# Expert-weight outer products in `experts_down`: plain fp32 operands, four one-bank PSUM tiles, evacuation on the scalar engine

A Trainium2 kernel in raw Bass, reviewed for correctness before it was run.

## The reference

~~~python
import math
import jax
import jax.numpy as jnp
from jax import lax
import numpy as np
D_MODEL = 1024
BATCH = 1
SEQ = 1024
DEPTH = 1
CONV_WIDTH = 4
RMS_EPS = 1e-6
LRU_WIDTH = D_MODEL
LRU_HEADS = 16
LRU_HEAD_DIM = LRU_WIDTH // LRU_HEADS
LRU_C = 8.0
SSD_INNER = 2 * D_MODEL
SSD_HEAD_DIM = 64
SSD_HEADS = SSD_INNER // SSD_HEAD_DIM
SSD_GROUPS = 4
SSD_HEADS_PER_GROUP = SSD_HEADS // SSD_GROUPS
SSD_STATE = 128
SSD_CHUNK = 128
SSD_CONV_DIM = SSD_INNER + 2 * SSD_GROUPS * SSD_STATE
PEER_HEADS = 8
PEER_KEYS = 128
PEER_EXPERTS = PEER_KEYS * PEER_KEYS
PEER_TOPK = 16
PEER_QUERY_DIM = 256
PEER_HALF = PEER_QUERY_DIM // 2
PEER_TOKEN_BLOCK = 128
IN_DIM = LRU_WIDTH + SSD_INNER + SSD_CONV_DIM + SSD_HEADS + 2 * D_MODEL
kernel_name = 'hybrid_rglru_ssd_peer_block'
def rms_norm(x, w):
    xf = x.astype(jnp.float32)
    y = xf * lax.rsqrt(jnp.mean(xf * xf, axis=-1, keepdims=True) + RMS_EPS)
    return (y * w.astype(jnp.float32)).astype(x.dtype)
def causal_depthwise_conv(x, w, b):
    y = lax.conv_general_dilated(
        x, w[:, None, :], window_strides=(1,), padding=[(CONV_WIDTH - 1, 0)],
        dimension_numbers=('NWC', 'WIO', 'NWC'), feature_group_count=x.shape[-1])
    return y + b
def rg_lru(x, w_a, b_a, w_x, b_x, lam):
    bsz, seqlen, _ = x.shape
    xh = x.reshape(bsz, seqlen, LRU_HEADS, LRU_HEAD_DIM)
    r = jax.nn.sigmoid(jnp.einsum('blhi,hij->blhj', xh, w_a).reshape(bsz, seqlen, LRU_WIDTH) + b_a)
    i = jax.nn.sigmoid(jnp.einsum('blhi,hij->blhj', xh, w_x).reshape(bsz, seqlen, LRU_WIDTH) + b_x)
    log_a = -LRU_C * r.astype(jnp.float32) * jax.nn.softplus(-lam.astype(jnp.float32))
    a = jnp.exp(log_a)
    u = jnp.sqrt(-jnp.expm1(2.0 * log_a)) * (i * x).astype(jnp.float32)
    def step(h, au):
        a_t, u_t = au
        h = a_t * h + u_t
        return h, h
    h0 = jnp.zeros((bsz, LRU_WIDTH), jnp.float32)
    _, hs = lax.scan(step, h0, (jnp.swapaxes(a, 0, 1), jnp.swapaxes(u, 0, 1)))
    return jnp.swapaxes(hs, 0, 1).astype(x.dtype)
def ssd_mixer(xbc, z, dt_raw, conv_w, conv_b, dt_bias, a_log, d_skip, norm_w):
    dtype = xbc.dtype
    f32 = jnp.float32
    bsz, seqlen, _ = xbc.shape
    G, HG, P, N, Q = SSD_GROUPS, SSD_HEADS_PER_GROUP, SSD_HEAD_DIM, SSD_STATE, SSD_CHUNK
    nc = seqlen // Q
    xbc = jax.nn.silu(causal_depthwise_conv(xbc, conv_w, conv_b)).astype(f32)
    xs, bm, cm = jnp.split(xbc, [SSD_INNER, SSD_INNER + G * N], axis=-1)
    xs = xs.reshape(bsz, nc, Q, G, HG, P)
    bm = bm.reshape(bsz, nc, Q, G, N)
    cm = cm.reshape(bsz, nc, Q, G, N)
    dt = jax.nn.softplus(dt_raw.astype(f32) + dt_bias.astype(f32))
    a = -jnp.exp(a_log.astype(f32))
    da = (dt * a).reshape(bsz, nc, Q, G, HG).transpose(0, 3, 4, 1, 2)
    xdt = xs * dt.reshape(bsz, nc, Q, G, HG)[..., None]
    a_cs = jnp.cumsum(da, axis=-1)
    causal = jnp.tril(jnp.ones((Q, Q), dtype=bool))
    decay_ls = jnp.exp(jnp.where(causal, a_cs[..., :, None] - a_cs[..., None, :], -jnp.inf))
    cb = jnp.einsum('bclgn,bcsgn->bgcls', cm, bm)
    y_diag = jnp.einsum('bghcls,bcsghp->bclghp', cb[:, :, None] * decay_ls, xdt)
    decay_states = jnp.exp(a_cs[..., -1:] - a_cs).transpose(0, 3, 4, 1, 2)
    states = jnp.einsum('bclgn,bclghp->bcghpn', bm, xdt * decay_states[..., None])
    chunk_decay = jnp.exp(a_cs[..., -1])
    def step(s, inp):
        dec, st = inp
        return dec[..., None, None] * s + st, s
    s0 = jnp.zeros((bsz, G, HG, P, N), f32)
    _, prev = lax.scan(step, s0, (jnp.moveaxis(chunk_decay, -1, 0), jnp.moveaxis(states, 1, 0)))
    prev = jnp.moveaxis(prev, 0, 1)
    decay_out = jnp.exp(a_cs).transpose(0, 3, 4, 1, 2)
    y_off = jnp.einsum('bclgn,bcghpn->bclghp', cm, prev) * decay_out[..., None]
    y = y_diag + y_off + xs * d_skip.astype(f32).reshape(G, HG)[:, :, None]
    y = y.reshape(bsz, seqlen, SSD_INNER)
    yg = (y * jax.nn.silu(z.astype(f32))).reshape(bsz, seqlen, G, SSD_INNER // G)
    y = rms_norm(yg, norm_w.reshape(G, SSD_INNER // G)).reshape(bsz, seqlen, SSD_INNER)
    return y.astype(dtype)
def peer_ffn(h, w_q, sub_keys, expert_down, expert_up):
    tokens = h.reshape(-1, D_MODEL)
    nblk = tokens.shape[0] // PEER_TOKEN_BLOCK
    K = PEER_TOPK
    def block(xb):
        t = xb.shape[0]
        q = (xb @ w_q).reshape(t, PEER_HEADS, 2, PEER_HALF)
        s = jnp.einsum('thpd,hpkd->thpk', q, sub_keys).astype(jnp.float32)
        sv, si = lax.top_k(s, K)
        cand = sv[:, :, 0, :, None] + sv[:, :, 1, None, :]
        cv, ci = lax.top_k(cand.reshape(t, PEER_HEADS, K * K), K)
        i1 = jnp.take_along_axis(si[:, :, 0, :], ci // K, axis=-1)
        i2 = jnp.take_along_axis(si[:, :, 1, :], ci % K, axis=-1)
        idx = i1 * PEER_KEYS + i2
        g = jax.nn.softmax(cv, axis=-1)
        u = expert_down[idx]
        act = jax.nn.gelu(jnp.einsum('thkd,td->thk', u, xb).astype(jnp.float32), approximate=False)
        v = expert_up[idx]
        return jnp.einsum('thk,thkd->td', (g * act).astype(xb.dtype), v)
    out = lax.map(block, tokens.reshape(nblk, PEER_TOKEN_BLOCK, D_MODEL))
    return out.reshape(h.shape)
def setup_inputs(seed: int = 0):
    key = jax.random.key(seed)
    ks = jax.random.split(key, 32)
    f32 = jnp.float32
    L = DEPTH
    def nrm(k, shape, scale):
        return jax.random.normal(k, shape, f32) * scale
    def gain(k, shape):
        return 1.0 + 0.05 * jax.random.normal(k, shape, f32)
    x = nrm(ks[0], (BATCH, SEQ, D_MODEL), 1.0)
    c = nrm(ks[1], (BATCH, D_MODEL), 1.0)
    w_ada = nrm(ks[2], (L, D_MODEL, 6 * D_MODEL), 0.5 * D_MODEL ** -0.5)
    b_ada = nrm(ks[3], (L, 6 * D_MODEL), 0.01)
    norm_pre_mix = gain(ks[4], (L, D_MODEL))
    norm_post_mix = gain(ks[5], (L, D_MODEL))
    norm_pre_ffn = gain(ks[6], (L, D_MODEL))
    norm_post_ffn = gain(ks[7], (L, D_MODEL))
    w_in = nrm(ks[8], (L, D_MODEL, IN_DIM), D_MODEL ** -0.5)
    lru_conv_w = nrm(ks[9], (L, CONV_WIDTH, LRU_WIDTH), CONV_WIDTH ** -0.5)
    lru_conv_b = nrm(ks[10], (L, LRU_WIDTH), 0.01)
    lru_wa = nrm(ks[11], (L, LRU_HEADS, LRU_HEAD_DIM, LRU_HEAD_DIM), LRU_HEAD_DIM ** -0.5)
    lru_ba = nrm(ks[12], (L, LRU_WIDTH), 0.01)
    lru_wx = nrm(ks[13], (L, LRU_HEADS, LRU_HEAD_DIM, LRU_HEAD_DIM), LRU_HEAD_DIM ** -0.5)
    lru_bx = nrm(ks[14], (L, LRU_WIDTH), 0.01)
    a_pow = jax.random.uniform(ks[15], (L, LRU_WIDTH), f32, 0.9, 0.999)
    a_base = a_pow ** (1.0 / LRU_C)
    lru_lambda = jnp.log(a_base) - jnp.log1p(-a_base)
    ssd_conv_w = nrm(ks[16], (L, CONV_WIDTH, SSD_CONV_DIM), CONV_WIDTH ** -0.5)
    ssd_conv_b = nrm(ks[17], (L, SSD_CONV_DIM), 0.01)
    dt0 = jnp.exp(jax.random.uniform(ks[18], (L, SSD_HEADS), f32, math.log(1e-3), math.log(1e-1)))
    ssd_dt_bias = dt0 + jnp.log(-jnp.expm1(-dt0))
    ssd_a_log = jnp.log(jax.random.uniform(ks[19], (L, SSD_HEADS), f32, 1.0, 16.0))
    ssd_d = 1.0 + 0.1 * jax.random.normal(ks[20], (L, SSD_HEADS), f32)
    ssd_norm_w = gain(ks[21], (L, SSD_INNER))
    w_lru_out = nrm(ks[22], (L, LRU_WIDTH, D_MODEL), LRU_WIDTH ** -0.5)
    w_ssd_out = nrm(ks[23], (L, SSD_INNER, D_MODEL), SSD_INNER ** -0.5)
    w_o = nrm(ks[24], (L, D_MODEL, D_MODEL), D_MODEL ** -0.5)
    peer_wq = nrm(ks[25], (L, D_MODEL, PEER_HEADS * PEER_QUERY_DIM), D_MODEL ** -0.5)
    peer_sub_keys = nrm(ks[26], (L, PEER_HEADS, 2, PEER_KEYS, PEER_HALF), PEER_HALF ** -0.5)
    peer_down = nrm(ks[27], (L, PEER_EXPERTS, D_MODEL), D_MODEL ** -0.5)
    peer_up = nrm(ks[28], (L, PEER_EXPERTS, D_MODEL), (PEER_HEADS * PEER_TOPK) ** -0.5)
    return {
        'x': x, 'c': c, 'w_ada': w_ada, 'b_ada': b_ada,
        'norm_pre_mix': norm_pre_mix, 'norm_post_mix': norm_post_mix,
        'norm_pre_ffn': norm_pre_ffn, 'norm_post_ffn': norm_post_ffn,
        'w_in': w_in, 'lru_conv_w': lru_conv_w, 'lru_conv_b': lru_conv_b,
        'lru_wa': lru_wa, 'lru_ba': lru_ba, 'lru_wx': lru_wx, 'lru_bx': lru_bx,
        'lru_lambda': lru_lambda, 'ssd_conv_w': ssd_conv_w, 'ssd_conv_b': ssd_conv_b,
        'ssd_dt_bias': ssd_dt_bias, 'ssd_a_log': ssd_a_log, 'ssd_d': ssd_d,
        'ssd_norm_w': ssd_norm_w, 'w_lru_out': w_lru_out, 'w_ssd_out': w_ssd_out,
        'w_o': w_o, 'peer_wq': peer_wq, 'peer_sub_keys': peer_sub_keys,
        'peer_down': peer_down, 'peer_up': peer_up,
    }
def reference(x, c, w_ada, b_ada, norm_pre_mix, norm_post_mix, norm_pre_ffn, norm_post_ffn,
              w_in, lru_conv_w, lru_conv_b, lru_wa, lru_ba, lru_wx, lru_bx, lru_lambda,
              ssd_conv_w, ssd_conv_b, ssd_dt_bias, ssd_a_log, ssd_d, ssd_norm_w,
              w_lru_out, w_ssd_out, w_o, peer_wq, peer_sub_keys, peer_down, peer_up):
    o1 = LRU_WIDTH
    o2 = o1 + SSD_INNER
    o3 = o2 + SSD_CONV_DIM
    o4 = o3 + SSD_HEADS
    o5 = o4 + D_MODEL
    c_act = jax.nn.silu(c)
    for l in range(DEPTH):
        mod = c_act @ w_ada[l] + b_ada[l]
        shift1, scale1, gate1, shift2, scale2, gate2 = jnp.split(mod[:, None, :], 6, axis=-1)
        h = rms_norm(x, norm_pre_mix[l]) * (1.0 + scale1) + shift1
        proj = h @ w_in[l]
        lru_x, ssd_z, ssd_xbc, ssd_dt, gate_lru, gate_ssd = jnp.split(proj, [o1, o2, o3, o4, o5], axis=-1)
        y_lru = rg_lru(causal_depthwise_conv(lru_x, lru_conv_w[l], lru_conv_b[l]),
                       lru_wa[l], lru_ba[l], lru_wx[l], lru_bx[l], lru_lambda[l])
        y_ssd = ssd_mixer(ssd_xbc, ssd_z, ssd_dt, ssd_conv_w[l], ssd_conv_b[l],
                          ssd_dt_bias[l], ssd_a_log[l], ssd_d[l], ssd_norm_w[l])
        merged = (jax.nn.sigmoid(gate_lru) * (y_lru @ w_lru_out[l])
                  + jax.nn.sigmoid(gate_ssd) * (y_ssd @ w_ssd_out[l]))
        x = x + gate1 * rms_norm(merged @ w_o[l], norm_post_mix[l])
        h = rms_norm(x, norm_pre_ffn[l]) * (1.0 + scale2) + shift2
        y_ffn = peer_ffn(h, peer_wq[l], peer_sub_keys[l], peer_down[l], peer_up[l])
        x = x + gate2 * rms_norm(y_ffn, norm_post_ffn[l])
    return x
_drawn_inputs = setup_inputs
def setup_inputs(seed=0):
    import zlib
    import numpy as np
    out = dict(_drawn_inputs(seed))
    spreads = {}
    factors = {'norm_post_ffn': 4.136, 'lru_ba': 8.0, 'lru_bx': 5.758, 'ssd_conv_b': 4.153}
    for name, (base, spread) in spreads.items():
        noise = np.random.default_rng([zlib.crc32(name.encode()), seed]).standard_normal(out[name].shape)
        drawn = base * np.exp(spread * noise) if base else spread * noise
        out[name] = jnp.asarray(drawn.astype(out[name].dtype))
    for name, factor in factors.items():
        out[name] = (out[name] * factor).astype(out[name].dtype)
    return out
~~~

## The kernel before

This version passed the check below.

Parts that the change does not touch are left out, as marked.

~~~python
from contextlib import ExitStack
import concourse.bass as bass
from concourse import mybir
F32 = mybir.dt.float32
F32R = mybir.dt.float32r
BF16 = mybir.dt.bfloat16
U32 = mybir.dt.uint32
ALU = mybir.AluOpType
ACT = mybir.ActivationFunctionType
AX = mybir.AxisListType
P = 128
T = 1024
TB = T // P
TH = 512
D = 1024
KD = D // P
CW = 4
EPS = 1e-6
LRU_C = 8.0
SI = 2048
SH = 32
SG = 4
SHG = SH // SG
SP_ = SI // SH
XBC = SI + 2 * SG * P
COL_LRU, COL_Z, COL_XBC = 0, D, D + SI
COL_DT = COL_XBC + XBC
COL_GATE = COL_DT + SH
NEG = -30000.0
VEC = {}
# ... lines 31 to 36 left out
VEC_TILES = ((0, 128), (128, 120), (248, 24))
assert _row == 272 and VEC["ssd_norm_w"] == 248
class Machine:
# ... lines 40 to 42 left out
    def sb(self, stack, name, shape, dt=F32):
        return stack.enter_context(self.nc.sbuf_tensor(name, shape, dt))
    def ps(self, stack, name, shape, dt=F32):
        return stack.enter_context(self.nc.psum_tensor(name, shape, dt))
    def kept_sem(self, name):
        return self.stack.enter_context(self.nc.semaphore(name))
    def sem(self, name):
        self.phase_sems.append(self.nc.alloc_semaphore(name))
# ... lines 51 to 56 left out
def vectors_and_norm(m, inp, keep):
    nc = m.nc
    with ExitStack() as st:
# ... lines 60 to 100 left out
        VECS = len(VEC)
# ... lines 102 to 110 left out
        SEGS = (0, 1, 3, 4, 2, 5)
        MOD_PIECES = 2 * len(SEGS)
        FIRST = 4
        TURNS = 2 * KD
        with nc.Block() as block:
# ... lines 116 to 170 left out
            def _(dve):
# ... lines 172 to 174 left out
                dve.wait_ge(c_ready, 1)
                dve.tensor_copy(c_wide[:], c_cols[:].unsqueeze(2).to_broadcast([P, KD, P])).then_inc(c_ready, 1)
                dve.wait_ge(std_ready, 1)
                dve.reciprocal(rstd[:], std[:]).then_inc(rstd_ready, 1)
# ... lines 179 to 181 left out
                def piece(n):
                    i, half = divmod(n, 2)
                    dve.wait_ge(piece_done, n + 1)
                    if i < 4:
                        blocks = slice(half * 4, half * 4 + 4)
                        dve.wait_ge(mod_step, 2 * n)
                        dve.tensor_tensor(diag[:], ps_r[n % 4][:].rearrange("p (a b) -> p a b", b=P),
                                          ident[:].unsqueeze(1).to_broadcast([P, 4, P]), ALU.mult).then_inc(piece_out, 1)
                        dve.wait_ge(piece_out, n + 1)
                        dve.reduce_sum(mod[:, i, blocks], diag[:], axis=AX.X).then_inc(mod_step, 1)
# ... lines 192 to 195 left out
                    else:
                        if n == 8:
                            dve.wait_ge(row_vecs_loaded, 16 * 4)
                        part = gate_rows[:, i - 4, half * TH:(half + 1) * TH]
                        dve.tensor_tensor(part, ps_r[n % 4][:], part, ALU.add).then_inc(piece_out, 1)
                for n in range(FIRST):
                    piece(n)
# ... lines 203 to 213 left out
                for n in range(TURNS):
# ... lines 215 to 217 left out
                    dve.tensor_scalar(h_full[:, n % 2, :], ps_a[n % 4][:], mult1[:, n // 2:n // 2 + 1],
                                      mod[:, 0, n // 2:n // 2 + 1], ALU.mult, ALU.add).then_inc(full_ready, 1)
                    if n >= 1:
                        low(n - 1)
# ... lines 222 to 226 left out
                dve.scalar_tensor_tensor(mod[:, 3, :], mod[:, 3, :], 1.0, cols[:, nw:nw + KD],
                                         ALU.add, ALU.mult).then_inc(mult_ready, 1)
                dve.wait_ge(piece_out, MOD_PIECES)
                dve.tensor_tensor(gate_rows[:], gate_rows[:], norm_rows[:], ALU.mult).then_inc(rows_ready, 1)
            @block.tensor
            def _(pe):
                pe.wait_ge(consts_ready, 5)
                pe.wait_ge(vec_loaded, 16 * VECS)
                for t, (row, n) in enumerate(VEC_TILES):
                    if t >= 2:
                        pe.wait_ge(cols_ready, t - 1)
                    pe.transpose(ps_a[t % 2][:, 0:n], rows[0:n, t, :], ident[0:n, 0:n]).then_inc(cols_turned, 1)
                pe.wait_ge(c_ready, 2)
                def piece(n):
# ... lines 241 to 275 left out
def alone(eng, passed):
    eng.sem_inc(passed, 1)
def ahead(eng, *sems, by=1):
    for sem in sems:
        eng.sem_inc(sem, by)
def of_buffer(i, u):
    return (i - u) * 8
def project_in(m, inp, keep, scratch):
    nc = m.nc
    N_LRU, N_XBC, N_Z, N_GATE = KD, XBC // P, SI // P, 2 * KD
    B_XBC = N_LRU
    B_Z = B_XBC + N_XBC
    B_GATE = B_Z + N_Z
    TILES = B_GATE + N_GATE
    pool_passed, act_passed = keep["pool_passed"], keep["act_passed"]
    ident, hT, cols, sp_in, sp_out = keep["ident"], keep["hT"], keep["cols"], keep["sp_in"], keep["sp_out"]
    with ExitStack() as st:
# ... lines 293 to 307 left out
        NS = KD + TB * SH
# ... lines 309 to 327 left out
        SEGMENTS = ((0, B_XBC, COL_LRU), (B_XBC, B_Z, COL_XBC - B_XBC * P),
# ... lines 329 to 337 left out
        with nc.Block() as block:
# ... lines 339 to 359 left out
            def _(pool):
# ... lines 361 to 365 left out
                pool.wait_ge(dt_split, 1)
                pool.tensor_tensor(dt_lo[:], dt_raw[:], dt_hi[:].bitcast(F32), ALU.subtract).then_inc(dt_split, 1)
                def cut(i, u, seg=0):
                    pool.wait_ge(w_loaded[u], of_buffer(i, u) + 16)
# ... lines 370 to 433 left out
            def _(act):
# ... lines 435 to 444 left out
                def conv(i, u, seg):
                    act.wait_ge(mm_done, i + 1)
                    wait_from(act, conv_step, i * 4 - 4)
                    act.copy(pre[:, u, CW - 1:], ps[u][:].rearrange("p h n -> p (h n)")).then_inc(evac_done, 1)
                    if seg == 1:
                        act.wait_ge(conv_step, i * 4 + 4)
# ... lines 451 to 462 left out
                def lru(j, q):
# ... lines 464 to 472 left out
                    if q == 1:
                        act.wait_ge(sig_done, j * 4 + 5)
                        act.wait_ge(scan_done, j + 1)
                        alone(act, act_passed)
                        act.activation(a_[:], r_[:], ACT.Exp, scale=sp_out[:, bass.ds(j, 1)]).then_inc(exp_done, 1)
                        act.activation(th[:], r_[:], ACT.Tanh, scale=sp_in[:, bass.ds(j, 1)]).then_inc(exp_done, 1)
                    if q == 2:
# ... lines 480 to 492 left out
            def _(dve):
# ... lines 494 to 497 left out
                dve.tensor_tensor(sp_in[:, KD:].rearrange("p (t h) -> p t h", h=SH),
                                  ps_dt[:, 0:TB * SH].rearrange("p (t h) -> p t h", h=SH),
                                  dt_bias[:].unsqueeze(1).to_broadcast([P, TB, SH]), ALU.add).then_inc(sp_dve, 1)
                dve.wait_ge(sp_act, 2)
                dve.tensor_scalar(s_u[:], s_e[:], 1.0, None, ALU.add).then_inc(sp_dve, 1)
                dve.wait_ge(sp_dve, 3)
                dve.scalar_tensor_tensor(s_c[:], s_u[:], -1.0, s_e[:], ALU.add, ALU.subtract).then_inc(sp_dve, 1)
                dve.reciprocal(s_abs[:], s_u[:]).then_inc(sp_dve, 1)
                dve.wait_ge(sp_dve, 5)
                dve.tensor_tensor(s_c[:], s_c[:], s_abs[:], ALU.mult).then_inc(sp_dve, 1)
                dve.wait_ge(sp_dve, 6)
                dve.wait_ge(sp_act, 3)
                dve.tensor_tensor(sp_out[:], sp_out[:], s_c[:], ALU.subtract).then_inc(sp_dve, 1)
                dve.wait_ge(sp_dve, 7)
                dve.scalar_tensor_tensor(sp_out[:], sp_in[:], 0.0, sp_out[:], ALU.max, ALU.add).then_inc(sp_dve, 1)
                dve.wait_ge(sp_dve, 8)
                dve.tensor_scalar(sp_in[:, 0:KD], sp_out[:, 0:KD], LRU_C, None, ALU.mult).then_inc(sp_dve, 1)
# ... lines 515 to 517 left out
                def conv(i, u, seg):
# ... lines 519 to 528 left out
                    dve.tensor_scalar(dst, pre[:, u, CW - 1:], col(VEC[w] + (CW - 1) * n), col(VEC[b]),
                                      ALU.mult, ALU.add).then_inc(conv_step, 1)
                    for s in range(1, CW):
                        tap = CW - 1 - s
                        dve.wait_ge(conv_step, i * 4 + s)
                        dve.scalar_tensor_tensor(dst, pre[:, u, tap:tap + T], col(VEC[w] + tap * n), dst,
                                                 ALU.mult, ALU.add).then_inc(conv_step, 1)
                pairs(dve, 0, B_XBC, lambda i, u: conv(i, u, 0))
                conv(B_XBC, 0, 1)
                conv(B_XBC + 1, 1, 1)
                pairs(dve, B_XBC + 2, B_Z, lambda i, u: conv(i, u, 1))
                with dve.Fori(0, KD) as j:
                    dve.wait_ge(exp_done, j * 2 + 3)
                    dve.tensor_tensor(v_[:], a_[:], a_[:], ALU.mult).then_inc(v_done, 1)
                    dve.wait_ge(v_done, j * 2 + 1)
                    dve.scalar_tensor_tensor(v_[:], v_[:], 1.0, th[:], ALU.add, ALU.mult).then_inc(v_done, 1)
                    dve.wait_ge(sqrt_done, j + 1)
                    dve.wait_ge(ix_done, j + 2)
                    dve.tensor_tensor(v_[:], sq[:], ix[:], ALU.mult).then_inc(u_done, 1)
                    dve.wait_ge(u_done, j + 2)
                    dve.wait_ge(h_stored, j * 16 + 16)
                    dve.tensor_tensor_scan(hl[:], a_[:], v_[:], 0.0, ALU.mult, ALU.add).then_inc(scan_done, 1)
def ssd(m, inp, keep, scratch):
    nc = m.nc
    CH = T // P
    W = SHG * SP_
    WT = W // P
# ... lines 556 to 558 left out
    with ExitStack() as st:
# ... lines 560 to 602 left out
        LAST = CH * SG - 1
# ... lines 604 to 610 left out
        with nc.Block() as block:
# ... lines 612 to 662 left out
            def _(pe):
# ... lines 664 to 671 left out
                def turn(c, u, g):
# ... lines 673 to 681 left out
                    pe.matmul(ps_cb[:, 0:P], b_tile, c_tile, start=True, stop=True, skip_group_check=True)
                    pe.transpose(ps_cb[:, P:2 * P], b_tile, ident[:]).then_inc(turned, 1)
                    wait_from(pe, ell_done, n * 8)
                    for q in range(2):
# ... lines 686 to 700 left out
                def multiply(c, u, g):
# ... lines 702 to 704 left out
                    wait_from(pe, state_done, n)
                    pe.matmul(ps_s[:], bt[:, v], xdd[:, v], start=True, stop=True).then_inc(state_mm, 1)
                    pe.wait_ge(yo_done, n * 2 + 2)
                    wait_from(pe, yg_done, n)
# ... lines 709 to 784 left out
            def _(dve):
                dve.tensor_copy(tri_r[:], tri[:]).then_inc(pre_dve, 1)
                dve.tensor_copy(ident_b[:], ident[:]).then_inc(pre_dve, 1)
                dve.wait_ge(pre_act, 1)
                dve.scalar_tensor_tensor(da[:], dt_all, -1.0, a_row[:].unsqueeze(1).to_broadcast([P, CH, SH]),
# ... lines 790 to 794 left out
                dve.tensor_tensor(dec_state[:].rearrange("p c h -> p (c h)"), ps_cb[:, 0:CH * SH],
                                  neg_acs[:].rearrange("p c h -> p (c h)"), ALU.add).then_inc(pre_dve, 1)
                dve.wait_ge(pre_dve, 5)
                dve.engine_nop().then_inc(pre_dve, 1)
# ... lines 799 to 813 left out
                def add_up(c, u, g):
# ... lines 815 to 820 left out
                    dve.wait_ge(pool_step, n * 4 + 4)
                    dve.tensor_tensor(yo[:, v], yo[:, v], x_d[:, v], ALU.add).then_inc(yo_done, 1)
                def add_state(c, u, g):
                    n = c * 4 + g
                    dve.wait_ge(state_mm, n + 1)
                    dve.tensor_tensor(state[:, g], state_dec[:], ps_s[:], ALU.add).then_inc(state_done, 1)
                def step(c, u, g):
                    n, v = c * 4 + g, g % 2
# ... lines 829 to 852 left out
def merge(m, inp, keep, scratch):
    nc = m.nc
    KINDS = 1 + SI // D
    STAGES = 2 * KINDS
    GW = SI // SG
# ... lines 858 to 860 left out
    with ExitStack() as st:
# ... lines 862 to 894 left out
        with nc.Block() as block:
# ... lines 896 to 926 left out
            def _(pool):
                pool.memset(eps[:], EPS).then_inc(eps_set, 1)
                ahead(pool, lo_done, by=2)
                def step(q, half, kind, gg, j):
                    u, b = j % 2, gg * 4 + (q * KD + j)
                    pool.wait_ge(hi_done, b + 1)
                    pool.wait_ge(mm_done, b + 3)
                    pool.tensor_tensor(w_lo[:, u], w_raw[:, u], w_hi[:, j].bitcast(F32), ALU.subtract).then_inc(lo_done, 1)
                stages(pool, nothing, step)
            @block.scalar
# ... lines 937 to 972 left out
            def _(dve):
                ahead(dve, y_lo_done, part_done, by=4)
                ahead(dve, add_done)
                def low(q, n, j):
# ... lines 977 to 979 left out
                    dve.wait_ge(y_hi_done, s + 1)
                    dve.tensor_tensor(at(y_lo), src, at(y_hi).bitcast(F32), ALU.subtract).then_inc(y_lo_done, 1)
                LATER = ((0, 2), (1, 0), (1, 2))
                PIECE = TH // 4
# ... lines 984 to 1003 left out
                def step(q, half, kind, gg, j):
# ... lines 1005 to 1009 left out
                    if kind == 0:
                        dve.tensor_tensor(into, ps[j][:], gates[:, j], ALU.mult).then_inc(part_done, 1)
                    else:
                        adds = n + (q - 1 - half) * KD
                        dve.wait_ge(add_done, adds + 1)
                        dve.tensor_tensor(part[:], ps[j][:], gates[:, j], ALU.mult).then_inc(part_done, 1)
                        dve.wait_ge(part_done, b + 5)
                        dve.tensor_tensor(into, part[:], into, ALU.add).then_inc(add_done, 1)
                    if q + 1 < STAGES:
                        low(q + 1, n, j)
# ... lines 1020 to 1045 left out
def post_mix(m, inp, keep, scratch):
    nc = m.nc
    ident, mod, gate_rows = keep["ident"], keep["mod"], keep["gate_rows"]
    DH = D // 2
    with ExitStack() as st:
# ... lines 1051 to 1077 left out
        with nc.Block() as block:
# ... lines 1079 to 1126 left out
            def _(dve):
                for k in range(KD):
                    low(dve, 0, k)
                for t in range(TB):
                    for which in range(2):
# ... lines 1132 to 1134 left out
                        if which == 0:
# ... lines 1136 to 1141 left out
                            dve.wait_ge(part_done, t + 1)
                            dve.tensor_tensor(x1[:, t % 2], x1[:, t % 2], x_in[:, t % 2], ALU.add).then_inc(x1_done, 1)
                        else:
                            if t >= 1:
# ... lines 1146 to 1174 left out
PH, PK, TOPK = 8, 128, 16
HP = 2 * PH
SEL_STEPS = 28
SCORES_READ = 6
# ... lines 1179 to 1189 left out
def select_keys(dve, b, step, keep, n):
# ... lines 1191 to 1210 left out
    dve.tensor_tensor(b["cand"][:], top[:, 0].unsqueeze(2).to_broadcast([P, TOPK, TOPK]),
                      top[:, 1].unsqueeze(1).to_broadcast([P, TOPK, TOPK]), ALU.add).then_inc(step, 1)
def select_picks(dve, b, step, exp_done, keep, n, out):
    iota, idx = keep["iota_row"], b["idx"]
# ... lines 1215 to 1237 left out
    for p in range(2):
        after(21 + 3 * p)
        dve.tensor_tensor(b["hit"][:], b["ij_f"][:, p].unsqueeze(2).to_broadcast([P, TOPK, TOPK]),
                          iota[:, 0:TOPK].unsqueeze(1).to_broadcast([P, TOPK, TOPK]), ALU.is_equal).then_inc(step, 1)
        after(22 + 3 * p)
        dve.tensor_tensor(b["hit"][:], b["hit"][:], b["idx_f"][:, p].unsqueeze(1).to_broadcast([P, TOPK, TOPK]),
# ... lines 1244 to 1259 left out
def queries(m, inp, keep, scratch):
# ... lines 1261 to 1263 left out
    with ExitStack() as st:
# ... lines 1265 to 1291 left out
        with nc.Block() as block:
# ... lines 1293 to 1305 left out
            def _(pool):
# ... lines 1307 to 1309 left out
                def cut(n, u):
# ... lines 1311 to 1314 left out
                    pool.wait_ge(hi_done, n + 1)
                    pool.tensor_tensor(w_lo[:, u], w_raw[:, u], w_hi[:, u].bitcast(F32), ALU.subtract).then_inc(lo_done, 1)
                pairs(pool, 0, HP, cut)
            @block.tensor
# ... lines 1319 to 1397 left out
            def _(dve):
# ... lines 1399 to 1403 left out
                for r in range(2):
                    dve.wait_ge(keys_cut, 2 * r + 1)
                    part = slice(r * 8, r * 8 + 8)
                    dve.tensor_tensor(key_lo[:, part, :], ps_k[:].rearrange("p a b c -> p (a b) c"),
                                      key_hi[:, part, :].bitcast(F32), ALU.subtract).then_inc(keys_cut, 1)
                dve.wait_ge(iota_set, 2)
                def q_low(n, u):
                    dve.wait_ge(q_hi_done, n + 1)
                    dve.tensor_tensor(q_lo[:], ps_qs[u][:].rearrange("p a b -> p (a b)"), q_hi[:].bitcast(F32),
                                      ALU.subtract).then_inc(q_lo_done, 1)
                def choose(h):
                    dve.wait_ge(s_block0, (h + 1) * 2)
# ... lines 1416 to 1420 left out
                with dve.Fori(1, PH) as h:
                    q_low(h * 2, 0)
                    choose(h - 1)
                    q_low(h * 2 + 1, 1)
                choose(PH - 1)
QB = 4
STEP_TOKENS = 16
STEPS = P // STEP_TOKENS
WT = 64
PIECES = 8
E1 = 128
def experts_down(m, inp, keep, scratch):
    nc = m.nc
    ident, h2, chosen, iota = keep["ident"], keep["h2T"], keep["chosen"], keep["iota_row"]
    sel_done = keep["sel_done"]
    with ExitStack() as st:
        raw = m.sb(st, "down_raw", [P, 2, D])
        d_hi = m.sb(st, "downT_hi", [P, 2, KD, P], F32R)
        d_lo = m.sb(st, "downT_lo", [P, 2, KD, P], F32R)
        gu = m.sb(st, "gelu_out", [P, 2, T])
        hit1 = m.sb(st, "hit_first", [P, 2, QB, P])
        a_ = m.sb(st, "first_weighted", [P, 2, QB, 2, P], F32R)
        b_ = m.sb(st, "hit_second", [P, 2, QB, P], F32R)
        wt = [m.sb(st, "weights_out", [P, E1, WT]),
              keep["y_acc"][:].rearrange("p a (e t) -> p (a e) t", t=WT)]
        pick_g_hi = m.sb(st, "pick_weight_hi", [P, P], F32R)
        pick_g_lo = m.sb(st, "pick_weight_lo", [P, P], F32R)
        pick_1, pick_2 = m.sb(st, "pick_first", [P, P]), m.sb(st, "pick_second", [P, P])
        sel = selection(m, st, "down_sel")
        ps_d = m.ps(st, "p5_down", [P, KD, P])
        ps_u = [m.ps(st, f"p5_u{i}", [P, TH]) for i in range(2)]
        ps_w = [m.ps(st, f"p5_w{i}", [P, QB, 2, P]) for i in range(2)]
        loaded = [m.sem(f"down_loaded{i}") for i in range(2)]
        s_loaded = m.sem("scores_loaded")
        turned = [m.sem(f"down_turned{i}") for i in range(2)]
        hi_done, lo_done = m.sem("down_hi_done"), m.sem("down_lo_done")
        u_done = [m.sem(f"u_done{i}") for i in range(2)]
        gelu_done = [m.sem(f"gelu_done{i}") for i in range(2)]
        gu_stored = [m.sem(f"gelu_stored{i}") for i in range(2)]
        picks_turned, picks_ready = m.sem("picks_turned"), m.sem("picks_ready")
        hit1_ready, b_ready, a_ready = m.sem("hit_first_ready"), m.sem("hit_second_ready"), m.sem("first_ready")
        w_mm = [m.sem(f"weights_mm{i}") for i in range(2)]
        w_hi_kept, w_kept = m.sem("weights_hi_kept"), m.sem("weights_kept")
        w_stored = [m.sem(f"weights_stored{i}") for i in range(2)]
        step, exp_done = m.sem("d_sel_step"), m.sem("d_sel_exp")
        pe_passed, sp_passed = m.sem("pe_passed"), m.sem("down_sp_passed")
        down = inp["peer_down"][0].rearrange("(e p) d -> e p d", p=P)
        PE1 = E1 // PIECES
        def blocks(eng, block):
            with eng.Fori(0, TB - 1) as o:
                block(o, False)
            block(TB - 1, True)
        def steps(eng, o, last, step_of):
            half = STEPS // 2
            for hh in range(2):
                end = last and hh == 1
                with eng.Fori(0, half - end) as r:
                    step_of(hh, r, o * STEPS + hh * half + r, True)
            if last:
                step_of(1, half - 1, TB * STEPS - 1, False)
        with nc.Block() as block:
            @block.sync
            def _(sp):
                def load(s, u):
# ... lines 1485 to 1487 left out
                def store_piece(tile, hh, piece, stored=None):
                    sp.dma_start(scratch["w"][bass.ds(tile, 1), :, bass.ds(piece * PE1, PE1), :].rearrange("o p e t -> (o p) e t"),
                                 wt[hh][:, bass.ds(piece * PE1, PE1), :]).then_inc(stored or w_stored[hh], 16)
                def load_scores(s):
                    sp.wait_ge(step, s * SEL_STEPS + SCORES_READ)
# ... lines 1493 to 1495 left out
                def halves(o, first, last):
                    for hh in range(2):
                        with sp.Fori(0, STEPS // 2) as r:
# ... lines 1499 to 1503 left out
                            if not (first and hh == 0):
                                sp.wait_ge(w_kept, (o * 2 + hh) * (STEPS * 2) + 4)
                                for u in range(2):
                                    store_piece(o * 2 + hh - 1, 1 - hh, r * 2 + u)
                halves(0, True, False)
                with sp.Fori(1, TB - 1) as o:
                    halves(o, False, False)
                halves(TB - 1, False, True)
                sp.wait_ge(w_kept, TB * STEPS * 4 + 4)
                for piece in range(PIECES):
                    store_piece(2 * TB - 1, 1, piece, keep["last_stored"][min(piece, 1)])
                for hh in range(2):
                    sp.wait_ge(w_stored[hh], 16 * (PIECES * (TB - hh) + 1))
                    sp.wait_ge(gu_stored[hh], 16 * (E1 // 2 + 1))
            @block.gpsimd
            def _(pool):
                ahead(pool, a_ready)
                def weighted(hh, r, s, more):
                    for b in range(4):
                        pool.wait_ge(w_mm[b % 2], s * 2 + (b // 2 + 1))
                        pool.wait_ge(hit1_ready, s * 4 + (b + 1))
                        alone(pool, keep["pool_passed"])
                        at = bass.ds(r * STEP_TOKENS + (hh * WT + b * QB), QB)
                        for part, pick in enumerate((pick_g_hi, pick_g_lo)):
                            pool.tensor_tensor(a_[:, b % 2, :, part, :], hit1[:, b % 2],
                                               pick[:, at].unsqueeze(2).to_broadcast([P, QB, P]).bitcast(F32), ALU.mult
                                               ).then_inc(a_ready, 1)
                def of_block(o, last):
                    pool.wait_ge(picks_ready, o * 4 + 4)
                    alone(pool, keep["pool_passed"])
                    steps(pool, o, last, weighted)
                blocks(pool, of_block)
            @block.tensor
            def _(pe):
                ahead(pe, *turned, *w_mm)
                def turn(s, u):
                    pe.wait_ge(loaded[u], s * 16 + 16)
                    for k in range(KD):
                        mm = pe.transpose(ps_d[:, k, :], raw[:, u, k * P:(k + 1) * P], ident[:])
                    mm.then_inc(turned[u], 1)
                def products(s, u, half):
                    if half == 0:
                        pe.wait_ge(lo_done, s * 2 + (u + 2))
                    pe.wait_ge(gelu_done[half], s * 2 + (u + 1))
                    n = 0
                    for k in range(KD):
                        for d, h in ((d_hi, 0), (d_hi, 1), (d_lo, 0)):
                            mm = pe.matmul(ps_u[half][:], d[:, u, k, :], h2[h][:, k, half * TH:(half + 1) * TH],
                                           start=(n == 0), stop=(n == 3 * KD - 1))
                            n += 1
                    mm.then_inc(u_done[half], 1)
                def weights(s, pair):
                    b1 = 2 * pair + 1
                    pe.wait_ge(b_ready, s * 4 + (b1 + 2))
                    pe.wait_ge(a_ready, s * 8 + (2 * b1 + 3))
                    pe.wait_ge(w_kept, s * 4 + (b1 + 3))
                    for b in (b1 - 1, b1):
                        for t in range(QB):
                            mm = pe.matmul(ps_w[b % 2][:, t].rearrange("p a e -> p (a e)"), b_[:, b % 2, t, :],
                                           a_[:, b % 2, t].rearrange("p a e -> p (a e)"),
                                           start=(t % 2 == 0), stop=(t % 2 == 1), skip_group_check=True)
                        mm.then_inc(w_mm[b % 2], 1)
                def of_step(hh, r, s, more):
                    products(s, 0, 0)
                    turn(s, 1)
                    products(s, 0, 1)
                    weights(s, 0)
                    products(s, 1, 0)
                    if more:
                        turn(s + 1, 0)
                    products(s, 1, 1)
                    weights(s, 1)
                def of_block(o, last):
                    pe.wait_ge(sel_done, o * PH + PH)
                    pe.wait_ge(w_kept, o * (STEPS * 4) + 4)
                    for j in range(3):
                        mm = pe.transpose(ps_w[0][:, j, 0, :], chosen[:, j, :], ident[:])
                    mm.then_inc(picks_turned, 1)
                    pe.wait_ge(picks_ready, o * 4 + 4)
                    alone(pe, pe_passed)
                    steps(pe, o, last, of_step)
                turn(0, 0)
                blocks(pe, of_block)
            @block.scalar
            def _(act):
                ahead(act, *gelu_done)
                ahead(act, *gu_stored, *w_stored, by=16)
                def cut(s, u):
                    act.wait_ge(turned[u], s + 2)
                    act.copy(d_hi[:, u], ps_d[:]).then_inc(hi_done, 1)
                def gelu(s, u, half):
                    act.wait_ge(u_done[half], s * 2 + (u + 1))
                    act.wait_ge(gu_stored[u], s * 16 + 16)
                    act.activation(gu[:, u, half * TH:(half + 1) * TH], ps_u[half][:], ACT.Gelu).then_inc(gelu_done[half], 1)
                def store(s, u):
                    for half in range(2):
                        act.wait_ge(gelu_done[half], s * 2 + (u + 2))
                    act.dma_start(scratch["gu"][bass.ds(s * 2 + u, 1)].rearrange("o p t -> (o p) t"), gu[:, u]
                                  ).then_inc(gu_stored[u], 16)
                def keep_high(hh, r, s, b):
                    act.wait_ge(w_mm[b % 2], s * 2 + (b // 2 + 2))
                    alone(act, keep["act_passed"])
                    act.copy(wt[hh][:, :, bass.ds(r * STEP_TOKENS + b * QB, QB)],
                             ps_w[b % 2][:, :, 0, :].rearrange("p t e -> p e t")).then_inc(w_hi_kept, 1)
                def of_block(o, last):
                    def of_step(hh, r, s, more):
                        gelu(s, 0, 0)
                        cut(s, 1)
                        gelu(s, 0, 1)
                        act.wait_ge(w_stored[hh], o * (16 * PIECES) + 16)
                        keep_high(hh, r, s, 0)
                        keep_high(hh, r, s, 1)
                        store(s, 0)
                        if not last:
                            select_act(act, sel, step, exp_done, s)
                        gelu(s, 1, 0)
                        if more:
                            cut(s + 1, 0)
                        gelu(s, 1, 1)
                        keep_high(hh, r, s, 2)
                        keep_high(hh, r, s, 3)
                        store(s, 1)
                    steps(act, o, last, of_step)
                cut(0, 0)
                blocks(act, of_block)
            @block.vector
            def _(dve):
                ahead(dve, lo_done, b_ready)
                ahead(dve, w_kept, by=4)
                ahead(dve, step, by=SEL_STEPS)
                def low(s, u):
                    dve.wait_ge(hi_done, s * 2 + (u + 1))
                    dve.tensor_tensor(d_lo[:, u], ps_d[:], d_hi[:, u].bitcast(F32), ALU.subtract).then_inc(lo_done, 1)
                def first(hh, r, s, b):
                    at = bass.ds(r * STEP_TOKENS + (hh * WT + b * QB), QB)
                    wide = lambda ap: ap[:, at].unsqueeze(2).to_broadcast([P, QB, P])
                    keys = iota[:].unsqueeze(1).to_broadcast([P, QB, P])
                    dve.wait_ge(w_mm[b % 2], s * 2 + (b // 2 + 1))
                    dve.tensor_tensor(hit1[:, b % 2], wide(pick_1), keys, ALU.is_equal).then_inc(hit1_ready, 1)
                    dve.tensor_tensor(b_[:, b % 2], wide(pick_2), keys, ALU.is_equal).then_inc(b_ready, 1)
                def keep_weights(hh, r, s, b):
                    at = wt[hh][:, :, bass.ds(r * STEP_TOKENS + b * QB, QB)]
                    dve.wait_ge(w_hi_kept, s * 4 + (b + 1))
                    dve.tensor_tensor(at, ps_w[b % 2][:, :, 1, :].rearrange("p t e -> p e t"), at, ALU.add
                                      ).then_inc(w_kept, 1)
                def of_block(o, last):
                    dve.wait_ge(picks_turned, o + 1)
                    dve.wait_ge(a_ready, o * (8 * STEPS) + 1)
                    dve.wait_ge(b_ready, o * (4 * STEPS) + 1)
                    dve.tensor_copy(pick_g_hi[:], ps_w[0][:, 0, 0, :]).then_inc(picks_ready, 1)
                    dve.tensor_copy(pick_1[:], ps_w[0][:, 1, 0, :]).then_inc(picks_ready, 1)
                    dve.tensor_copy(pick_2[:], ps_w[0][:, 2, 0, :]).then_inc(picks_ready, 1)
                    dve.wait_ge(picks_ready, o * 4 + 3)
                    dve.tensor_tensor(pick_g_lo[:], ps_w[0][:, 0, 0, :], pick_g_hi[:].bitcast(F32), ALU.subtract
                                      ).then_inc(picks_ready, 1)
                    dve.wait_ge(picks_ready, o * 4 + 4)
                    alone(dve, keep["dve_passed"])
                    def of_step(hh, r, s, more):
                        first(hh, r, s, 0)
                        first(hh, r, s, 1)
                        low(s, 1)
                        h = r + hh * (STEPS // 2)
                        if not last:
                            dve.wait_ge(s_loaded, s * 16 + 16)
                            select_keys(dve, sel, step, keep, s)
                        keep_weights(hh, r, s, 0)
                        keep_weights(hh, r, s, 1)
                        first(hh, r, s, 2)
                        first(hh, r, s, 3)
                        if not last:
                            select_picks(dve, sel, step, exp_done, keep, s,
                                         lambda which: chosen[:, which, bass.ds(h * TOPK, TOPK)])
                        if more:
                            low(s + 1, 0)
                        keep_weights(hh, r, s, 2)
                        keep_weights(hh, r, s, 3)
                    steps(dve, o, last, of_step)
                low(0, 0)
                blocks(dve, of_block)
GT = 4
def experts_up(m, inp, keep, scratch, out):
    nc = m.nc
    gate_rows, last_stored = keep["gate_rows"], keep["last_stored"]
    GROUPS = E1 // GT
    SLOTS = 2 * TB
    with ExitStack() as st:
        up_raw = m.sb(st, "up_raw", [P, 2, D])
        gu = m.sb(st, "gelu_in", [P, 2, T])
        w = m.sb(st, "weights_in", [P, 2, T])
        g_hi = m.sb(st, "coef_hi", [P, 2, GT, T], F32R)
        g_lo = m.sb(st, "coef_lo", [P, 2, GT, T], F32R)
        up_hi = m.sb(st, "up_hi", [P, 2, GT, D], F32R)
        up_lo = m.sb(st, "up_lo", [P, 2, GT, D], F32R)
        acc = keep["y_acc"]
        x1 = m.sb(st, "x1_in", [P, 2, D])
        stat = m.sb(st, "y_stat", [P, TB, 3])
        eps = m.sb(st, "eps6", [P, 1])
# ... lines 1701 to 1711 left out
        with nc.Block() as block:
# ... lines 1713 to 1743 left out
            def _(pool):
                pool.memset(eps[:], EPS).then_inc(eps_set, 1)
                def cut(g, v):
                    for j in range(GT):
                        n, u = g * GT + j, j % 2
                        pool.wait_ge(up_hi_done, n + 1)
                        pool.tensor_tensor(up_lo[:, v, j, :], up_raw[:, u], up_hi[:, v, j, :].bitcast(F32),
                                           ALU.subtract).then_inc(up_lo_done, 1)
                pairs(pool, 0, GROUPS, cut)
            @block.scalar
# ... lines 1754 to 1773 left out
            def _(dve):
                def coef(g, v, j):
# ... lines 1776 to 1781 left out
                    dve.tensor_tensor(g_lo[:, v, j, :], gu[:, u], g_hi[:, v, j, :].bitcast(F32), ALU.subtract
                                      ).then_inc(g_lo_done, 1)
                def add(g, s):
                    dve.wait_ge(y_mm, g * SLOTS + (s + 1))
                    wait_from(dve, added, g * SLOTS + (s + 1 - SLOTS))
                    part = acc[:, s // 2, (s % 2) * TH:(s % 2 + 1) * TH]
                    if isinstance(g, int) and g == 0:
                        if s == 0:
                            dve.wait_ge(last_stored[0], 16)
                            dve.wait_ge(last_stored[1], 16 * (PIECES - 1))
                        dve.tensor_copy(part, ps_y[s % 8][:]).then_inc(added, 1)
                    else:
                        dve.tensor_tensor(part, ps_y[s % 8][:], part, ALU.add).then_inc(added, 1)
                def group(g, v):
                    for j in range(GT):
# ... lines 1797 to 1801 left out
                def finish(t):
# ... lines 1803 to 1808 left out
                    dve.wait_ge(x1_loaded[t % 2], 16 * (t // 2 + 1))
                    dve.tensor_tensor(acc[:, t, :], acc[:, t, :], x1[:, t % 2], ALU.add).then_inc(summed, 1)
                for s in range(SLOTS):
                    add(GROUPS - 1, s)
# ... lines 1813 to 1851 left out
def build(nc, inp, out):
    scratch = {}
    for name, shape in (("xbc", [XBC, T]), ("z", [SI, T]), ("gates", [2 * D, T]), ("y_lru", [D, T]), ("y_ssd", [SI, T]),
                        ("x1", [T, D]), ("h2", [D, T]), ("scores", [TB * PH, P, 2, PK]), ("gu", [E1, P, T]),
                        ("w", [T // WT, P, E1, WT])):
        scratch[name] = nc.dram_tensor(f"scratch_{name}", shape, F32, kind="Internal").ap()
# ... lines 1858 to 1901 left out
_INS = ["x", "c", "w_ada", "b_ada", "norm_pre_mix", "norm_post_mix", "norm_pre_ffn", "norm_post_ffn", "w_in",
# ... lines 1903 to 1905 left out
_OUTS = [((1, T, D), "float32")]
def kernel(**inputs):
# ... lines 1908 to 1913 left out
    for name in _INS:
        a = _np.ascontiguousarray(inputs[name])
        arrays[f"in_{name}_dram"] = a
        inp[name] = nc.dram_tensor(f"in_{name}_dram", a.shape, _mybir.dt.from_np(a.dtype), kind="ExternalInput").ap()
    shape, dtype = _OUTS[0]
    out = nc.dram_tensor("out_0_dram", shape, _mybir.dt.from_np(_np.dtype(dtype)), kind="ExternalOutput").ap()
# ... lines 1920 to 1923 left out
~~~

## The change

The step that builds each token's expert-weight matrix used high and low float32r halves of the pick weights, which needed two Pool products, a double-width matmul and an ACT copy followed by a DVE add. The change feeds plain fp32 one-hot and weighted tiles to the matmul, so one Pool product and one ACT copy per group of four tokens are enough. The four PSUM banks become one tile per group `b`, so a group's bank is reused only a full step later. The DVE loses its evacuation work, and `w_kept` is now raised by ACT.

~~~diff
--- before.py
+++ after.py
@@ -1438,19 +1438,18 @@
         d_hi = m.sb(st, "downT_hi", [P, 2, KD, P], F32R)
         d_lo = m.sb(st, "downT_lo", [P, 2, KD, P], F32R)
         gu = m.sb(st, "gelu_out", [P, 2, T])
         hit1 = m.sb(st, "hit_first", [P, 2, QB, P])
-        a_ = m.sb(st, "first_weighted", [P, 2, QB, 2, P], F32R)
-        b_ = m.sb(st, "hit_second", [P, 2, QB, P], F32R)
+        a_ = m.sb(st, "first_weighted", [P, 2, QB, P])
+        b_ = m.sb(st, "hit_second", [P, 2, QB, P])
         wt = [m.sb(st, "weights_out", [P, E1, WT]),
               keep["y_acc"][:].rearrange("p a (e t) -> p (a e) t", t=WT)]
-        pick_g_hi = m.sb(st, "pick_weight_hi", [P, P], F32R)
-        pick_g_lo = m.sb(st, "pick_weight_lo", [P, P], F32R)
+        pick_g = m.sb(st, "pick_weight", [P, P])
         pick_1, pick_2 = m.sb(st, "pick_first", [P, P]), m.sb(st, "pick_second", [P, P])
         sel = selection(m, st, "down_sel")
         ps_d = m.ps(st, "p5_down", [P, KD, P])
         ps_u = [m.ps(st, f"p5_u{i}", [P, TH]) for i in range(2)]
-        ps_w = [m.ps(st, f"p5_w{i}", [P, QB, 2, P]) for i in range(2)]
+        ps_w = [m.ps(st, f"p5_w{i}", [P, QB, P]) for i in range(4)]
         loaded = [m.sem(f"down_loaded{i}") for i in range(2)]
         s_loaded = m.sem("scores_loaded")
         turned = [m.sem(f"down_turned{i}") for i in range(2)]
         hi_done, lo_done = m.sem("down_hi_done"), m.sem("down_lo_done")
@@ -1459,9 +1458,9 @@
         gu_stored = [m.sem(f"gelu_stored{i}") for i in range(2)]
         picks_turned, picks_ready = m.sem("picks_turned"), m.sem("picks_ready")
         hit1_ready, b_ready, a_ready = m.sem("hit_first_ready"), m.sem("hit_second_ready"), m.sem("first_ready")
         w_mm = [m.sem(f"weights_mm{i}") for i in range(2)]
-        w_hi_kept, w_kept = m.sem("weights_hi_kept"), m.sem("weights_kept")
+        w_kept = m.sem("weights_kept")
         w_stored = [m.sem(f"weights_stored{i}") for i in range(2)]
         step, exp_done = m.sem("d_sel_step"), m.sem("d_sel_exp")
         pe_passed, sp_passed = m.sem("pe_passed"), m.sem("down_sp_passed")
         down = inp["peer_down"][0].rearrange("(e p) d -> e p d", p=P)
@@ -1523,14 +1522,13 @@
                         pool.wait_ge(w_mm[b % 2], s * 2 + (b // 2 + 1))
                         pool.wait_ge(hit1_ready, s * 4 + (b + 1))
                         alone(pool, keep["pool_passed"])
                         at = bass.ds(r * STEP_TOKENS + (hh * WT + b * QB), QB)
-                        for part, pick in enumerate((pick_g_hi, pick_g_lo)):
-                            pool.tensor_tensor(a_[:, b % 2, :, part, :], hit1[:, b % 2],
-                                               pick[:, at].unsqueeze(2).to_broadcast([P, QB, P]).bitcast(F32), ALU.mult
-                                               ).then_inc(a_ready, 1)
+                        pool.tensor_tensor(a_[:, b % 2], hit1[:, b % 2],
+                                           pick_g[:, at].unsqueeze(2).to_broadcast([P, QB, P]), ALU.mult
+                                           ).then_inc(a_ready, 1)
                 def of_block(o, last):
-                    pool.wait_ge(picks_ready, o * 4 + 4)
+                    pool.wait_ge(picks_ready, o * 3 + 3)
                     alone(pool, keep["pool_passed"])
                     steps(pool, o, last, weighted)
                 blocks(pool, of_block)
             @block.tensor
@@ -1554,15 +1552,14 @@
                     mm.then_inc(u_done[half], 1)
                 def weights(s, pair):
                     b1 = 2 * pair + 1
                     pe.wait_ge(b_ready, s * 4 + (b1 + 2))
-                    pe.wait_ge(a_ready, s * 8 + (2 * b1 + 3))
-                    pe.wait_ge(w_kept, s * 4 + (b1 + 3))
+                    pe.wait_ge(a_ready, s * 4 + (b1 + 2))
+                    pe.wait_ge(w_kept, s * 4 + (b1 + 1))
                     for b in (b1 - 1, b1):
                         for t in range(QB):
-                            mm = pe.matmul(ps_w[b % 2][:, t].rearrange("p a e -> p (a e)"), b_[:, b % 2, t, :],
-                                           a_[:, b % 2, t].rearrange("p a e -> p (a e)"),
-                                           start=(t % 2 == 0), stop=(t % 2 == 1), skip_group_check=True)
+                            mm = pe.matmul(ps_w[b][:, t], b_[:, b % 2, t, :], a_[:, b % 2, t],
+                                           start=(t == 0), stop=(t == QB - 1), skip_group_check=True)
                         mm.then_inc(w_mm[b % 2], 1)
                 def of_step(hh, r, s, more):
                     products(s, 0, 0)
                     turn(s, 1)
@@ -1576,18 +1573,19 @@
                 def of_block(o, last):
                     pe.wait_ge(sel_done, o * PH + PH)
                     pe.wait_ge(w_kept, o * (STEPS * 4) + 4)
                     for j in range(3):
-                        mm = pe.transpose(ps_w[0][:, j, 0, :], chosen[:, j, :], ident[:])
+                        mm = pe.transpose(ps_w[0][:, j, :], chosen[:, j, :], ident[:])
                     mm.then_inc(picks_turned, 1)
-                    pe.wait_ge(picks_ready, o * 4 + 4)
+                    pe.wait_ge(picks_ready, o * 3 + 3)
                     alone(pe, pe_passed)
                     steps(pe, o, last, of_step)
                 turn(0, 0)
                 blocks(pe, of_block)
             @block.scalar
             def _(act):
                 ahead(act, *gelu_done)
+                ahead(act, w_kept, by=4)
                 ahead(act, *gu_stored, *w_stored, by=16)
                 def cut(s, u):
                     act.wait_ge(turned[u], s + 2)
                     act.copy(d_hi[:, u], ps_d[:]).then_inc(hi_done, 1)
@@ -1599,38 +1597,37 @@
                     for half in range(2):
                         act.wait_ge(gelu_done[half], s * 2 + (u + 2))
                     act.dma_start(scratch["gu"][bass.ds(s * 2 + u, 1)].rearrange("o p t -> (o p) t"), gu[:, u]
                                   ).then_inc(gu_stored[u], 16)
-                def keep_high(hh, r, s, b):
+                def keep_weights(hh, r, s, b):
                     act.wait_ge(w_mm[b % 2], s * 2 + (b // 2 + 2))
                     alone(act, keep["act_passed"])
                     act.copy(wt[hh][:, :, bass.ds(r * STEP_TOKENS + b * QB, QB)],
-                             ps_w[b % 2][:, :, 0, :].rearrange("p t e -> p e t")).then_inc(w_hi_kept, 1)
+                             ps_w[b][:].rearrange("p t e -> p e t")).then_inc(w_kept, 1)
                 def of_block(o, last):
                     def of_step(hh, r, s, more):
                         gelu(s, 0, 0)
                         cut(s, 1)
                         gelu(s, 0, 1)
                         act.wait_ge(w_stored[hh], o * (16 * PIECES) + 16)
-                        keep_high(hh, r, s, 0)
-                        keep_high(hh, r, s, 1)
+                        keep_weights(hh, r, s, 0)
+                        keep_weights(hh, r, s, 1)
                         store(s, 0)
                         if not last:
                             select_act(act, sel, step, exp_done, s)
                         gelu(s, 1, 0)
                         if more:
                             cut(s + 1, 0)
                         gelu(s, 1, 1)
-                        keep_high(hh, r, s, 2)
-                        keep_high(hh, r, s, 3)
+                        keep_weights(hh, r, s, 2)
+                        keep_weights(hh, r, s, 3)
                         store(s, 1)
                     steps(act, o, last, of_step)
                 cut(0, 0)
                 blocks(act, of_block)
             @block.vector
             def _(dve):
                 ahead(dve, lo_done, b_ready)
-                ahead(dve, w_kept, by=4)
                 ahead(dve, step, by=SEL_STEPS)
                 def low(s, u):
                     dve.wait_ge(hi_done, s * 2 + (u + 1))
                     dve.tensor_tensor(d_lo[:, u], ps_d[:], d_hi[:, u].bitcast(F32), ALU.subtract).then_inc(lo_done, 1)
@@ -1640,24 +1637,16 @@
                     keys = iota[:].unsqueeze(1).to_broadcast([P, QB, P])
                     dve.wait_ge(w_mm[b % 2], s * 2 + (b // 2 + 1))
                     dve.tensor_tensor(hit1[:, b % 2], wide(pick_1), keys, ALU.is_equal).then_inc(hit1_ready, 1)
                     dve.tensor_tensor(b_[:, b % 2], wide(pick_2), keys, ALU.is_equal).then_inc(b_ready, 1)
-                def keep_weights(hh, r, s, b):
-                    at = wt[hh][:, :, bass.ds(r * STEP_TOKENS + b * QB, QB)]
-                    dve.wait_ge(w_hi_kept, s * 4 + (b + 1))
-                    dve.tensor_tensor(at, ps_w[b % 2][:, :, 1, :].rearrange("p t e -> p e t"), at, ALU.add
-                                      ).then_inc(w_kept, 1)
                 def of_block(o, last):
                     dve.wait_ge(picks_turned, o + 1)
-                    dve.wait_ge(a_ready, o * (8 * STEPS) + 1)
+                    dve.wait_ge(a_ready, o * (4 * STEPS) + 1)
                     dve.wait_ge(b_ready, o * (4 * STEPS) + 1)
-                    dve.tensor_copy(pick_g_hi[:], ps_w[0][:, 0, 0, :]).then_inc(picks_ready, 1)
-                    dve.tensor_copy(pick_1[:], ps_w[0][:, 1, 0, :]).then_inc(picks_ready, 1)
-                    dve.tensor_copy(pick_2[:], ps_w[0][:, 2, 0, :]).then_inc(picks_ready, 1)
-                    dve.wait_ge(picks_ready, o * 4 + 3)
-                    dve.tensor_tensor(pick_g_lo[:], ps_w[0][:, 0, 0, :], pick_g_hi[:].bitcast(F32), ALU.subtract
-                                      ).then_inc(picks_ready, 1)
-                    dve.wait_ge(picks_ready, o * 4 + 4)
+                    dve.tensor_copy(pick_g[:], ps_w[0][:, 0, :]).then_inc(picks_ready, 1)
+                    dve.tensor_copy(pick_1[:], ps_w[0][:, 1, :]).then_inc(picks_ready, 1)
+                    dve.tensor_copy(pick_2[:], ps_w[0][:, 2, :]).then_inc(picks_ready, 1)
+                    dve.wait_ge(picks_ready, o * 3 + 3)
                     alone(dve, keep["dve_passed"])
                     def of_step(hh, r, s, more):
                         first(hh, r, s, 0)
                         first(hh, r, s, 1)
@@ -1665,19 +1654,15 @@
                         h = r + hh * (STEPS // 2)
                         if not last:
                             dve.wait_ge(s_loaded, s * 16 + 16)
                             select_keys(dve, sel, step, keep, s)
-                        keep_weights(hh, r, s, 0)
-                        keep_weights(hh, r, s, 1)
                         first(hh, r, s, 2)
                         first(hh, r, s, 3)
                         if not last:
                             select_picks(dve, sel, step, exp_done, keep, s,
                                          lambda which: chosen[:, which, bass.ds(h * TOPK, TOPK)])
                         if more:
                             low(s + 1, 0)
-                        keep_weights(hh, r, s, 2)
-                        keep_weights(hh, r, s, 3)
                     steps(dve, o, last, of_step)
                 low(0, 0)
                 blocks(dve, of_block)
 GT = 4
~~~

## The check

The check is the build for the chip, then a run in the instruction-level simulator with its race detector on. The run must end, and the outputs must be finite and agree with the reference within bounds. The ways it can end:

A. it passes
B. a data race: two accesses to the same memory (SBUF, PSUM or DRAM) that nothing orders, a PSUM bank conflict among them
C. a semaphore race: a wait that different increments can meet, or an increment or clear that is not ordered with a wait and can change what the wait sees
D. deadlock or hang: instructions wait on each other for ever, whether the build finds the cycle, the simulator stops, or the run times out
E. NaN or inf turns up in an output or on the way
F. wrong values: finite, but they differ from the reference by more than the check allows
G. a read of memory that was never written or still holds another tile's data, or an access out of bounds
H. the build refuses the kernel: no space, an operand or instruction that the hardware rules do not allow, or a check of the builder such as low-precision accumulation
I. the chip stops the program with an error

## The review, before the run

**PSUM space.** `ps_d` takes 2 banks and `ps_u` takes 2. `ps_w` was 2 tiles of 4 KiB and is now 4 tiles of `QB*P*4` = 2048 B. The total is 8 banks before and after, and each `ps_w[b]` is exactly one bank.

**Written bits.** `start=(t == 0)` clears the whole bank, and t = 1..3 write disjoint columns whose bits are then clear, so they overwrite. The Trainium skill's PSUM page lists this as a valid idiom: only the first matmul in the bank starts, and the columns are disjoint. The old code relied on it too, with two tokens per bank. The three pick transposes share bank `ps_w[0]`, accumulate nothing, and are followed by a fresh start.

**Reuse of `ps_w[b]`.** `w_kept` holds 4 plus the number of evacuations. Pair 0 of step s reuses banks 0 and 1, so 4(s-1)+2 evacuations are needed, which is a value of 4s+2. The wait `s * 4 + (b1 + 1)` with b1=1 gives that. Pair 1 needs 4s evacuations, a value of 4s+4, and b1=3 gives that. At s=0 the lead of 4 satisfies both. ACT is now the only incrementer: `ahead(act, w_kept, by=4)` comes first, then its copies in order.

**ACT read of `ps_w[b]`.** The wait is `w_mm[b % 2] >= s*2 + (b//2 + 2)` with a lead of 1. That means 2s+1 groups done for b=0,1 and 2s+2 for b=2,3. While ACT reads bank b, PE may write only other banks.

**Pick transposes into `ps_w[0]`.** PE waits for `w_kept >= o*32+4`, so ACT has read everything from earlier blocks. DVE copies after `picks_turned`. PE and Pool wait for `o * 3 + 3`, which matches three copies per block.

**`a_`, `b_`, `hit1` (two slots each).** Writers wait for `w_mm[b%2] >= 2s + b//2 + 1`, so the slot's previous matmul is finished. `a_ready` now counts 4 per step plus 1. PE waits for `s*4 + (b1 + 2)`, covering both groups. DVE waits for `o*(4*STEPS)+1` before rewriting `pick_g`. Pool's read of `hit1` precedes its `a_ready` increment, and that precedes the matmul.

**`wt` and the stores.** ACT is now the sole writer. SP waits for `(o*2+hh)*16+4`, and one half holds 4 steps × 4 groups = 16. ACT still waits for `w_stored[hh]` at `o*128+16`. The final store waits for 260 = 64·4+4. The chain to `experts_up` still runs ACT, `w_kept`, SP, DMA, `last_stored`, DVE.

**Lost ordering through DVE.** DVE no longer waits on ACT evacuation. `first` is still bounded by `w_mm`, and `low` by `hi_done`. `select_picks` takes `exp_done`, which should bound the selection buffers as in `queries`; its body is not shown. `chosen` is rewritten only after `picks_turned`.

**Deadlock.** ACT's copies sit where `keep_high` sat, and they depend only on PE and on `w_stored`. SP's and PE's waits on `w_kept` now have fewer predecessors than before. No new cycle appears.

**Final counts.** `a_ready` ends at 257 and PE waits for 63·4+5 = 257. `w_mm` ends at 129 and ACT waits for 129. No increment of `a_ready` or `w_mm` is left unobserved at the end of the phase.

**Shapes and dtypes.** Both matmul operands are F32, 128×128, with output `[P, P]`. The ACT copy goes from `[P, e, t]` to a `[P, 128, 4]` slice. The Pool broadcast needs no bitcast now. SBUF use shrinks. No visible use of `w_hi_kept`, `pick_g_hi` or `pick_g_lo` remains.

**Numerics.** A one-hot product in full fp32 is at least as accurate as the high-plus-low sum, and key selection is untouched.

**Least trust.** The four-region group `start=(t == 0), stop=(t == QB - 1)` in fp32, together with the shifted `w_kept` threshold. Both work out with numbers.

A 91%, B 2%, C 2%, D 1%, E 0.5%, F 1.5%, G 0.5%, H 1%, I 0.5%

Forecast: A.

## The result

The version passed the check. It also gave the right result on a Trainium2 chip.

## Which parts matter

Each of these was run through the same check:

- the change without its part at lines 1580 to 1590 (from `mm = pe.transpose(ps_w[0][:, j, 0, :], chosen[:, j, :], ident[:])`) of the kernel before: was refused by the build ("IndexError: too many indices for AP: access pattern is 3-dimensional, but 4 were indexed /   line 1534, in experts_down: @block.tensor /   line 1583, in _: blocks(pe, of_block)")

## Why

The version passes because three regrouped resources were recounted consistently: the PSUM tiles, the single `w_kept` producer, and the Pool and pick counters. The slips named below were not run unless stated.

**PSUM tiles.** `ps_w` goes from two tiles of 4 KiB per partition to four of `QB * P * 4` = 2048 bytes. With 4 KiB for `ps_d` and two 2 KiB `ps_u` tiles, the phase fills 16 KiB before and after. Within a tile, `start=(t == 0), stop=(t == QB - 1)` starts only the first matmul. The other three write other columns, whose written-bits that start has cleared, so they overwrite. The Trainium skill's page on PSUM describes this idiom for disjoint columns.

**Reuse of `ps_w[b]`.** ACT raises `w_kept` by 4 ahead and then four times per step. Before pair 0 of step s, PE waits for 4s+2. That is the lead plus the 4(s-1) copies of earlier steps plus the copies of groups 0 and 1 in step s-1. Before pair 1 it waits for 4s+4, which is every copy up to step s-1. A threshold two lower for pair 0 would no longer cover those two copies. The order would then rest on the `gelu_done` wait in `products(s, 0, 0)`, since ACT issues both copies before the `gelu(s, 1, 0)` of step s-1 that this wait needs. The old `b1+3` would also be safe, only tighter.

**One producer of `w_kept`.** Both the lead and the copies are now on ACT, and DVE's `ahead` is gone. A lead left on both engines would put `w_kept` four too high and loosen every wait on it. A lead on neither would hang block 0. PE's `pe.wait_ge(w_kept, o * (STEPS * 4) + 4)` stands before its transposes and before all `products` of the block. ACT's first copy stands after `gelu(s, 0, 0)`, which needs those products.

**Pool and pick counts.** Pool raises `a_ready` once per group, so it ends at 1 + 64·4 = 257, and PE's last wait is 63·4+5 = 257. Had DVE's wait stayed at `o * (8 * STEPS) + 1`, block 1 would want 65 while 33 was the most available. DVE waits there before the pick copies, and Pool's next products stand behind `picks_ready`, so both would stop. `picks_ready` grows by 3 per block, in line with `o * 3 + 3` on DVE, PE and Pool.

**Pick transposes.** They write `ps_w[0]` only after `w_kept` shows all earlier copies done. DVE reads after `picks_turned`. PE's next matmul there waits for `picks_ready`.

**`wt` and `y_acc`.** ACT is the only writer in this phase. It waits for `w_stored[hh]`, and SP stores after `w_kept`. The last `w_kept` is 260, equal to SP's `TB * STEPS * 4 + 4`. `experts_up` then waits for `last_stored`.

**What the run with a part left out shows.** Lines 1580 to 1590 left as before were refused with "IndexError: too many indices for AP: access pattern is 3-dimensional, but 4 were indexed". This ties the transpose's indexing to the new tile shape. The build stopped there, so it says nothing of that part's other two changes, the `picks_ready` wait and ACT's lead on `w_kept`.

**Not settled.** No run that got through the build varies a threshold, and no error figures are printed, so the accuracy of the fp32 product against the two-part one is unmeasured beyond the bounds. DVE used to wait for ACT's copies in each step. That the selection buffers stay ordered without this rests on lines left out and on the passing race detector.

## On a chip

The check counts a PSUM bank conflict among its data races. The Trainium skill's page on PSUM says that such collisions raise an error and can give wrong data on silicon. For this version the chip run gave the right result, and the `w_kept`, `w_mm`, `picks_turned` and `picks_ready` waits keep PE, ACT and DVE apart on each `ps_w` bank. Nothing shown says whether it is faster.

## The review in hindsight

The forecast was right. What decided it was working `w_kept` out as "4 plus the number of evacuations" and testing both pairs against it, then matching the last values 257, 129 and 260 with their last waits. It also looked for ordering that vanished with DVE's evacuation, and said openly that the body of `select_picks` was not shown, though a few of its lines are printed.

One claim went further than its support. "A one-hot product in full fp32 is at least as accurate as the high-plus-low sum" was stated without a source. The check shows only that the outputs stay within bounds. This did not affect the letter.

## What to carry to other kernels

When evacuation moves from one engine to another, move the semaphore's initial lead with it, and recompute every wait as lead plus increments so far, down to the last trip. When a tile is reshaped or an instruction per group is dropped, follow the tile and its counter to every user: here one part left in its old form was refused by the build over an index. When several matmul groups share a PSUM bank in this way, check on each use of the bank that the start flag is on the first matmul issued there alone, that this matmul covers the partition quadrants of the later ones, and that the groups' columns are disjoint.
